# A change to a kernel

A Trainium2 kernel in Tile. Each change is traced through the code before it is run; then its result is given, and at the end why.

## The inputs

From the reference program:

~~~python
D_MODEL = 1024
BATCH = 1
SEQ = 256
DEPTH = 2
N_A_LAYERS = DEPTH // 2
N_B_LAYERS = DEPTH - N_A_LAYERS
GDN_HEADS = 8
GDN_HEAD_DIM = D_MODEL // GDN_HEADS
GDN_WIDTH = GDN_HEADS * GDN_HEAD_DIM
CONV_K = 4
GDN_CHUNK = 64
A_IN_COLS = 4 * GDN_WIDTH + 2 * GDN_HEADS
MOBA_HEADS = 8
MOBA_HEAD_DIM = D_MODEL // MOBA_HEADS
MOBA_WIDTH = MOBA_HEADS * MOBA_HEAD_DIM
MOBA_BLOCK = 256
MOBA_TOP_K = 3
MOBA_Q_CHUNK = 32
DEEPNORM_ALPHA = (2 * DEPTH) ** 0.25
DEEPNORM_BETA = (8 * DEPTH) ** -0.25
LN_EPS = 1e-5
RMS_EPS = 1e-6
kernel_name = "yoco_gated_deltanet_moba_deepnorm"
_drawn_inputs = setup_inputs
def setup_inputs(seed: int = 0) -> dict:
    key = jax.random.key(seed)
    ks = jax.random.split(key, 16)
    nrm = jax.random.normal
    f32 = jnp.float32
    x = nrm(ks[0], (BATCH, SEQ, D_MODEL), f32)
    a_w_in = nrm(ks[1], (N_A_LAYERS, D_MODEL, A_IN_COLS), f32) * D_MODEL ** -0.5
    a_conv_w = nrm(ks[2], (N_A_LAYERS, CONV_K, 3 * GDN_WIDTH), f32) * CONV_K ** -0.5
    a_A_log = jnp.log(jax.random.uniform(ks[3], (N_A_LAYERS, GDN_HEADS), f32, 1.0, 16.0))
    dt = jnp.exp(jax.random.uniform(ks[4], (N_A_LAYERS, GDN_HEADS), f32,
                                    math.log(1e-3), math.log(1e-1)))
    a_dt_bias = jnp.log(jnp.expm1(dt))
    a_norm_w = 1.0 + 0.02 * nrm(ks[5], (N_A_LAYERS, GDN_HEAD_DIM), f32)
    a_w_out = nrm(ks[6], (N_A_LAYERS, GDN_WIDTH, D_MODEL), f32) * GDN_WIDTH ** -0.5 * DEEPNORM_BETA
    a_ln_g = 1.0 + 0.02 * nrm(ks[7], (N_A_LAYERS, D_MODEL), f32)
    a_ln_b = 0.02 * nrm(ks[8], (N_A_LAYERS, D_MODEL), f32)
    b_w_kv = nrm(ks[9], (D_MODEL, 2 * MOBA_WIDTH), f32) * D_MODEL ** -0.5
    b_w_in = nrm(ks[10], (N_B_LAYERS, D_MODEL, 2 * MOBA_WIDTH), f32) * D_MODEL ** -0.5
    b_w_out = nrm(ks[11], (N_B_LAYERS, MOBA_WIDTH, D_MODEL), f32) * MOBA_WIDTH ** -0.5 * DEEPNORM_BETA
    b_ln_g = 1.0 + 0.02 * nrm(ks[12], (N_B_LAYERS, D_MODEL), f32)
    b_ln_b = 0.02 * nrm(ks[13], (N_B_LAYERS, D_MODEL), f32)
    return {"x": x, "a_w_in": a_w_in, "a_conv_w": a_conv_w, "a_A_log": a_A_log,
            "a_dt_bias": a_dt_bias, "a_norm_w": a_norm_w, "a_w_out": a_w_out,
            "a_ln_g": a_ln_g, "a_ln_b": a_ln_b, "b_w_kv": b_w_kv, "b_w_in": b_w_in,
            "b_w_out": b_w_out, "b_ln_g": b_ln_g, "b_ln_b": b_ln_b}
def setup_inputs(seed=0):
    import zlib
    import numpy as np
    out = dict(_drawn_inputs(seed))
    spreads = {}
    factors = {'a_norm_w': 8.0, 'a_ln_g': 2.864, 'a_ln_b': 2.924, 'b_ln_g': 2.884, 'b_ln_b': 2.747}
    for name, (base, spread) in spreads.items():
        noise = np.random.default_rng([zlib.crc32(name.encode()), seed]).standard_normal(out[name].shape)
        drawn = base * np.exp(spread * noise) if base else spread * noise
        out[name] = __import__('jax').numpy.asarray(drawn.astype(out[name].dtype))
    for name, factor in factors.items():
        out[name] = (out[name] * factor).astype(out[name].dtype)
    return out
~~~

## The kernel

This version passes the check below. Parts that the changes do not touch are left out, as marked.

~~~python
import numpy as np
from contextlib import ExitStack
import concourse.bacc as bacc
import concourse.bass as bass
import concourse.tile as tile
from concourse import mybir
from concourse._compat import with_exitstack
from concourse.bass_utils import run_bass_kernel_spmd
from concourse.masks import make_identity
F32 = mybir.dt.float32
F32R = mybir.dt.float32r
U8 = mybir.dt.uint8
AF = mybir.ActivationFunctionType
ALU = mybir.AluOpType
PSUM = bass.MemoryType.PSUM
DRAM = bass.MemoryType.DRAM
P = 128
T = 256
NT = T // P
D = 1024
KC = D // P
H = 8
ALPHA = 4 ** 0.25
QSCALE = P ** -0.5
RMS_EPS = 1e-6
LN_EPS = 1e-5
NEG = -1e30
NU = 9
NR = 5
NA, NB = 4, 4
RANKS = [0.5, 1.5, 4.5, 6, 8, 8]
AHEAD = 900
STEP = 1
MAXLOW = 3
R_E = 5
R_KQ, R_V, R_Z, R_INV, R_SOLVE, R_ATT, R_BZ = 5, 5, 2, 2, 2, 5, 1
INVERSE = [('gpsimd', 'p'), ('gpsimd', 'p')]
START = 650.0
WARM = 9
SPINE = ([("z", 0)] + [("kq", h) for h in range(8)] + [("v", h) for h in range(4)] + [("z", 1)]
         + [("v", h) for h in range(4, 8)] + [("z", 2), ("z", 3)])
def granules():
    g = []
    for what, i in SPINE:
        if what == "kq":
            g.append((("k", i), "a_w_in", 0, 8, 1024 + i * P, P))
            g.append((("q", i), "a_w_in", 0, 8, i * P, P))
        elif what == "v":
            g.append((("v", i), "a_w_in", 0, 8, 2048 + i * P, P))
        else:
            g.append((("z", i), "a_w_in", 0, 8, 3072 + i * 256, 256))
    def halves(name, w, c0):
        for k in range(2):
            for c in range(2):
                g.append(((name, c, k), w, 4 * k, 4, c0 + c * 512, 512))
    halves("o", "a_w_out", 0)
    for c in range(2):
        for k in range(2):
            g.append((("bv", c, k), "b_w_kv", 4 * k, 4, 1024 + c * 512, 512))
    for h in range(H):
        g.append((("bk", h), "b_w_kv", 0, 8, h * P, P))
        g.append((("bq", h), "b_w_in", 0, 8, h * P, P))
    for h in range(H):
        g.append((("bz", h), "b_w_in", 0, 8, 1024 + h * P, P))
    halves("bo", "b_w_out", 0)
    return g
# ... lines 67 to 86 left out
class Clock:
    def __init__(self, nc):
        self.t = {}
        self.wrote, self.last, self.old = {}, {}, {}
        self.dge, self.dma = 0.0, 3200.0
        self.table = None
        for name in ("tensor", "scalar", "vector", "gpsimd", "sync"):
            setattr(self, name, _Noted(getattr(nc, name), self))
    @staticmethod
    def span(ap):
        step = ap.ap[0][0]
        lo = ap.offset % step if step else ap.offset
        return lo, lo + 1 + sum((n - 1) * abs(s) for s, n in list(ap.ap)[1:])
    @staticmethod
    def size(ap):
        n = 1
        for _, m in list(ap.ap)[1:]:
            n *= m
        return n
    def ready(self, ap, eng=None):
        if not hasattr(ap, "offset"):
            ap = ap[tuple(slice(None) for _ in ap.shape)]
        lo, hi = self.span(ap)
        return max([t + self.latency(e, eng) for a, b, t, e in self.wrote.get(ap.tensor.name, ())
                    if a < hi and lo < b], default=None)
    @staticmethod
    def latency(src, dst):
        if src is None:
            return 0
        if dst == mybir.EngineType.PE:
            return 0 if src == dst else 250
        return 200 if src == mybir.EngineType.PE else 130
    def rotate(self, ring, tile, bufs):
        ring.append(tile.name)
        if len(ring) > bufs + 1:
            self.old[tile.name] = ring[-1 - bufs]
    def note(self, ins):
        outs = [o.bass_ap for o in ins.outs if hasattr(o, "bass_ap")]
        reads = [o.bass_ap for o in ins.ins if hasattr(o, "bass_ap")]
        eng = ins.engine
        start = self.t.get(eng, START)
        for r in reads:
            start = max(start, self.ready(r, eng) or 0.0)
        for o in outs:
            if o.tensor.name not in self.wrote and o.tensor.name in self.old:
                start = max(start, self.last.get(self.old[o.tensor.name], 0.0) + 150)
        n = max([self.size(a) for a in outs + reads], default=1)
        scalars = 60 * any(self.size(a) == 1 for a in reads[1:])
        src = eng
        if ins.opcode == "DMACopy":
            src = None
            soft = eng == mybir.EngineType.Pool
            self.t[eng] = start + (1040 if soft else 60)
            if not soft:
                self.dge = max(self.dge, start) + 475
                start = self.dge
            total = n * outs[0].ap[0][1] * 4
            self.dma = max(self.dma, start + 850) + total / 400
            end = self.dma + 1040
        else:
            if ins.opcode == "Matmult":
                passes = 4 if reads[0].dtype == F32 and not ins.is_transpose else 1
                m = self.size(reads[1])
                rate = 2.4 if reads[0].dtype == F32 else 2.26
                cost = max(passes * self.size(reads[0]) / rate, min(passes, 2) * m / 1.2 + 2) + 1
                if reads[0].ap[0][1] <= 32:
                    cost = 15
                cost *= 2 if start < 5800 else 1
            elif eng == mybir.EngineType.Activation:
                cost = 80 + 0.833 * n + 1.05 * scalars + 65 * (len(outs) > 1)
                func = {AF.Silu: 1, AF.Exp: 2}.get(getattr(ins, "func", None))
                if func and func != self.table:
                    self.table = func
                    cost += 1280
            elif eng == mybir.EngineType.DVE:
                psum = any(a.tensor.name.startswith("ps_") for a in reads)
                single = ins.opcode in ("TensorCopy", "TensorScalarPtr") and len(reads) - bool(scalars) == 1
                cost = 68 + scalars + n * (6 if ins.opcode == "Reciprocal" else 0.52 if single and not psum else 1.042)
            elif ins.opcode == "TensorTensor":
                cost = 155 + 1.75 * n if ins.outs[0].bass_ap.tensor.name.startswith("inv") else 800 + 190 * n
            else:
                cost = 100 + n
            end = start + cost
            self.t[eng] = end
        for o in outs:
            lo, hi = self.span(o)
            w = self.wrote.setdefault(o.tensor.name, [])
            w[:] = [e for e in w if not (lo <= e[0] and e[1] <= hi)] + [(lo, hi, end, src)]
        for a in outs + reads:
            self.last[a.tensor.name] = max(self.last.get(a.tensor.name, 0.0), end)
class _Noted:
    def __init__(self, eng, clock):
        self._eng, self._clock = eng, clock
    def __getattr__(self, name):
        f = getattr(self._eng, name)
        def call(*args, **kw):
            r = f(*args, **kw)
            self._clock.note(r.ins)
            return r
        return call
class Pipeline:
    ENGINES = {"t": mybir.EngineType.PE, "a": mybir.EngineType.Activation,
               "v": mybir.EngineType.DVE, "p": mybir.EngineType.Pool}
    def __init__(self, clock):
        self.clock, self.chains, self.n, self.ahead = clock, [], 0, AHEAD
        self.others = lambda: []
    def at(self, e):
        return self.clock.t.get(self.ENGINES[e], START)
    def now(self):
        return self.at("t")
    def there(self, ap, e):
        t = self.clock.ready(ap, self.ENGINES[e])
        return t is not None and t <= max(self.now(), self.at(e))
    def idle(self, engines):
        return all(self.at(e) <= self.now() + self.ahead for e in engines if e in "av")
    def can(self, c):
        engines, needs = c[2]
        return self.idle(engines) and all(n() if callable(n) else self.there(n, engines[0]) for n in needs)
    def add(self, gen, rank=5):
        self.n += 1
        self.chains.append([rank, self.n, ("t", ()), gen])
        self.chains.sort(key=lambda c: c[:2])
    def step(self, c):
        need = next(c[3], None)
        if need is None:
            self.chains.remove(c)
        else:
            c[2] = need
    def serve(self):
        def once():
            extra = self.others()
            for c in list(self.chains) + [None]:
                while extra and (c is None or extra[0][0] <= c[0]):
                    _, can, do = extra.pop(0)
                    if can:
                        do()
                        return True
                if c is not None and self.can(c):
                    self.step(c)
                    return True
            return False
        while once():
            pass
    def run(self, steps):
        for _ in steps:
            self.serve()
    def wait(self, until):
        start = self.now()
        while not until():
            self.serve()
            if until():
                break
            self.clock.t[self.ENGINES["t"]] = self.now() + 40
            if self.now() > start + 1e5:
                raise RuntimeError("the chains wait for each other")
    def operands(self, *aps):
        self.wait(lambda: all(self.there(a, "t") for a in aps))
@with_exitstack
def body(ctx, tc, x, xt, cst_in, w0, wp, a_ln_g, a_ln_b, b_ln_g, b_ln_b, out):
    ctx.enter_context(tc.manual_schedule())
    nc = Clock(tc.nc)
    pipe = Pipeline(nc)
    rings, ended = {}, set()
    def rot(pool, shape, dtype, tag, name, bufs):
        assert tag in ("raw", "hi", "lo") or free(tag)(), (tag, name)
        t = pool.tile(shape, dtype, tag=tag, name=name, bufs=bufs)
        nc.rotate(rings.setdefault(tag, [bufs]), t, bufs)
        return t
    def free(tag, n=1):
        def test():
            ring = rings.get(tag, [9])
            last = len(ring) - ring[0]
            return all(ring[i] in ended for i in range(max(1, last), max(1, last + n)))
        return test
    def end(*tiles):
        ended.update(getattr(t, "tensor", t).name for t in tiles)
    cst = ctx.enter_context(tc.tile_pool(name="cst", bufs=1))
    act = ctx.enter_context(tc.tile_pool(name="act", bufs=1))
    tmp = ctx.enter_context(tc.tile_pool(name="tmp", bufs=2))
    wraw = ctx.enter_context(tc.tile_pool(name="wraw", bufs=NR))
    whl = ctx.enter_context(tc.tile_pool(name="whl", bufs=NU))
    dram = ctx.enter_context(tc.tile_pool(name="scr", bufs=1, space=DRAM))
    psA = ctx.enter_context(tc.tile_pool(name="psA", bufs=NA, space=PSUM))
    psB = ctx.enter_context(tc.tile_pool(name="psB", bufs=NB, space=PSUM))
    def f32(ap):
        return ap.bitcast(F32)
    def bank(shape, name):
        return rot(psB, [P] + shape, F32, "b", name, NB)
    def acc(name):
        ring = rings.get("a", [9])
        old = ring[-NA] if len(ring) > NA else None
        pipe.wait(lambda: free("a")() and (old is None or nc.last[old] + 150 <= pipe.now() + 50))
        return rot(psA, [P, 512], F32, "a", name, NA)
    def small(name, shape=(P, NT, H)):
        return cst.tile(list(shape), F32, name=name)
    specs, idx = [], {}
    for key, _, _, nk, _, n in granules():
        idx[key] = len(specs)
        specs.append((nk, n))
    units = [(j, s) for j, (nk, n) in enumerate(specs) for s in range(0, nk * n, 1024)]
    first = {}
    for u, (j, s) in enumerate(units):
        first.setdefault(j, u)
    raws, hls, lows_due = {}, {}, []
    n_raw, n_split, n_used = [2], [3], [0]
    def load_raw():
        u = n_raw[0]
        raws[u] = rot(wraw, [P, 1024], F32, "raw", f"raw{u}", NR)
        n_raw[0] += 1
        for c in [slice(0, 512), slice(512, 1024)] if u == 2 else [slice(0, 1024)]:
            nc.sync.dma_start(raws[u][:, c], wp[u - 2][:, c])
    def high():
        u = n_split[0]
        n = specs[units[u][0]][1]
        n_split[0] += 1
        hi = rot(whl, [P, 1024], F32R, "hi", f"hi{u}", NU)
        lo = rot(whl, [P, 1024], F32R, "lo", f"lo{u}", NU)
        hls[u] = [w.rearrange("p (k n) -> p k n", n=n) for w in (hi, lo)]
        nc.scalar.copy(hi, raws[u])
        lows_due.append((u, hi, lo))
    def low():
        u, hi, lo = lows_due.pop(0)
        nc.vector.tensor_sub(lo, raws.pop(u), f32(hi))
        if n_raw[0] < len(units):
            load_raw()
    def rank(u):
        d = u - n_used[0]
        return RANKS[min(d, len(RANKS) - 1)]
    def splits():
        r = []
        if lows_due:
            u, hi, _ = lows_due[0]
            r.append((rank(u), pipe.idle("v") and pipe.there(hi, "v"), low))
        u = n_split[0]
        if u < min(len(units), n_used[0] + NU) and len(lows_due) < MAXLOW:
            free = u < NU + 2 or nc.last[hls[u - NU][1].tensor.name] <= max(pipe.now(), pipe.at("a"))
            r.append((rank(u) + 0.1, free and pipe.idle("a") and pipe.there(raws[u], "a"), high))
        return sorted(r, key=lambda e: e[0])
    class Granule:
        def __init__(self, key):
            self.j = idx[key]
        def __getitem__(self, k):
            n = specs[self.j][1]
            u, k = first[self.j] + k * n // 1024, k % (1024 // n)
            pipe.wait(lambda: n_split[0] - len(lows_due) > u)
            return [w[:, k, :] for w in hls[u]]
    class Chunks:
        def __init__(self, w, kcs):
            self.w, self.kcs = w, kcs
        def __getitem__(self, i):
            return self.w[self.kcs[i]]
    def release(key):
        j = idx[key]
        n_used[0] = max(n_used[0], max(u + 1 for u in range(len(units)) if units[u][0] == j))
    def proj_fm(ps, w, th, tl):
        for kc in range(KC):
            wh, wl = w[kc]
            pipe.operands(wh, wl, th[:, kc, :], tl[:, kc, :])
            nc.tensor.matmul(ps, wh, th[:, kc, :], start=(kc == 0), stop=False)
            nc.tensor.matmul(ps, wh, tl[:, kc, :], start=False, stop=False)
            nc.tensor.matmul(ps, wl, th[:, kc, :], start=False, stop=(kc == KC - 1))
            if kc % STEP == STEP - 1:
                yield
    def proj_tm(ps, w, kcs, t, th, tl, start, stop):
        sl = slice(t * P, (t + 1) * P)
        for i, kc in enumerate(kcs):
            wh, wl = w[i]
            pipe.operands(wh, wl, th[:, kc, sl], tl[:, kc, sl])
            last = i == len(kcs) - 1
            nc.tensor.matmul(ps, th[:, kc, sl], wh, start=(start and i == 0), stop=False)
            nc.tensor.matmul(ps, th[:, kc, sl], wl, start=False, stop=False)
            nc.tensor.matmul(ps, tl[:, kc, sl], wh, start=False, stop=(stop and last))
            if last or i % STEP == STEP - 1:
                yield
    x_sb = act.tile([P, KC, T], F32, tag="x", name="x_sb")
    zraw = act.tile([P, KC, 272], F32, tag="ME", name="zraw")
    xv = x[0].rearrange("(t p) d -> p t d", p=P)
    cst_sb = cst.tile([P, 113], F32, name="cst_sb")
# ... lines 365 to 367 left out
    pieces = [slice(0, 1), slice(1, 2), slice(2, 3), slice(3, 5), slice(5, 7), slice(7, 8)]
# ... lines 369 to 375 left out
    ones = cst.tile([P, P], F32, name="ones")
    nc.vector.memset(ones, 1.0)
    warm = cst.tile([P, 1], F32, name="warm")
    nc.scalar.activation(warm, ones[:, 0:1], AF.Exp)
    ps_warm = acc("ps_warm")
    def keep_warm(n):
        for _ in range(n):
            nc.tensor.matmul(ps_warm[:, 0:P], ones, ones, start=True, stop=True)
    keep_warm(WARM)
    end(ps_warm)
    ident = cst.tile([P, P], F32, name="ident")
    make_identity(tc.nc, ident)
    ups = cst.tile([P, P], F32, name="ups")
    nc.gpsimd.affine_select(ups, ones, pattern=[[1, P]], compare_op=ALU.is_ge, fill=0.0,
                            base=0, channel_multiplier=-1)
    lows = cst.tile([P, P], F32, name="lows")
    nc.gpsimd.affine_select(lows, ones, pattern=[[-1, P]], compare_op=ALU.is_gt, fill=0.0,
                            base=0, channel_multiplier=1)
    qmask = cst.tile([P, T], F32, name="qmask")
    nc.gpsimd.memset(qmask, 0.0)
    nc.gpsimd.affine_select(qmask[:, P:T], qmask[:, 0:P], pattern=[[-1, P]], compare_op=ALU.is_ge,
                            fill=NEG, base=0, channel_multiplier=1)
    half = cst.tile([P, 16], F32, name="half")
    nc.gpsimd.memset(half, 0.5)
    nhalf = cst.tile([P, 16], F32, name="nhalf")
    nc.gpsimd.memset(nhalf, -0.5)
    mf = cst.tile([P, 4, 16], F32, name="mf")
    for op, base, sign in ((ALU.is_ge, -16, 1), (ALU.is_ge, 31, -1)):
        nc.gpsimd.affine_select(mf, ones[:, 0:64].rearrange("p (a b) -> p a b", a=4) if sign > 0 else mf,
                                pattern=[[-32 * sign, 4], [0, 16]], compare_op=op, fill=0.0,
                                base=base, channel_multiplier=sign)
    for k in range(3):
        nc.gpsimd.tensor_add(mf[:, 3, :], mf[:, 3, :], mf[:, k, :])
    m32 = cst.tile([P, 1, 32], U8, name="m32")
    nc.gpsimd.memset(m32, 0)
    nc.gpsimd.tensor_copy(m32[:, 0, 0:16], mf[:, 3, :])
    blocks = [slice(32 * b, 32 * b + 32) for b in range(4)]
    XI = [cst.tile([P, 8, 32], F32, name=f"XI{g}") for g in range(2)]
    for b in blocks:
        for g in range(2):
            nc.gpsimd.tensor_copy(XI[g][b], ident[b, b].unsqueeze(1).to_broadcast([32, 8, 32]))
    xh = act.tile([P, KC, T], F32R, tag="xh", name="xh")
    xl = act.tile([P, KC, T], F32R, tag="xl", name="xl")
    def x_part(hi, lo, raw):
        yield "a", [raw]
        nc.scalar.copy(hi, raw)
        yield "v", [hi]
        nc.vector.tensor_sub(lo, raw, f32(hi))
    for k in pieces:
        pipe.add(x_part(xh[:, k], xl[:, k], x_sb[:, k]), 0)
    def first_split():
        for c in (slice(0, 512), slice(512, 1024)):
            yield from x_part(first_hl[0][:, c], first_hl[1][:, c], raws[2][:, c])
        raws.pop(2)
        load_raw()
    first_hl = [rot(whl, [P, 1024], F32R, w, f"{w}2", NU) for w in ("hi", "lo")]
    hls[2] = [w.rearrange("p (k n) -> p k n", n=P) for w in first_hl]
    pipe.add(first_split(), 0.5)
    pipe.others = splits
    ME = act.tile([P, H, 2, 384], F32, tag="ME", name="ME")
    M = [ME[:, h, 0, :] for h in range(H)]
    E = [ME[:, h, 1, :] for h in range(H)]
    beta = small("beta")
    bag = cst.tile([P, NT, 16], F32, name="bag")
    gcs = cst.tile([P, 3, H], F32, name="gcs")
    nnw = cst.tile([P, 1], F32, name="nnw")
    n_E, n_D, n_ba = [0], [0], [0]
    def taps():
        yield "v", [cst_sb]
        nc.vector.tensor_scalar_mul(nnw, cw[:, 96:97], -1.0)
# ... lines 446 to 471 left out
        ps = bank([512], "ps_gc")
# ... lines 473 to 484 left out
        ps = bank([NT, P], "ps_gb")
# ... lines 486 to 500 left out
    def conv(ps, ft, dst, then=None):
        yield "a", [ps, cst_sb, free("cv")]
        cv = rot(tmp, [P, T], F32, "cv", "cv", 6)
        nc.scalar.activation(cv, ps, AF.Copy, scale=cw[:, 72 + ft:73 + ft])
# ... lines 505 to 519 left out
    kq = [act.tile([P, 4, 2, T], F32, tag=f"kq{i}", name=f"kq{i}") for i in range(2)]
# ... lines 521 to 524 left out
    md = dram.tile([2, 8, P + 1, P], F32, name="md")
    td = dram.tile([2, 2, 8, 8, 16, 16], F32, name="td")
    def fl(a):
        return a.rearrange("p h t -> p (h t)")
    def kq_head(h):
        for i, nm in enumerate("kq"):
            ps = acc("ps_kq")
            yield from proj_fm(ps[:, 0:T], Granule((nm, h)), xh, xl)
            release((nm, h))
            dst = kq[h // 4][:, h % 4, i, :]
            pipe.add(conv(ps[:, 0:T], h + (8 if i == 0 else 0), dst, gs_head(h) if i else None), R_KQ)
    def gs_head(h):
# ... lines 537 to 550 left out
        for t, gt in enumerate((g0, g1)):
# ... lines 552 to 554 left out
            end(jk)
            nc.vector.tensor_tensor_reduce(jk, gt[:, 0, 0:P], ident, op0=ALU.mult, op1=ALU.add,
                                           accum_out=ssk[:, h, t:t + 1], scale=1.0, scalar=0.0)
        cn = cneg[:, h, :]
# ... lines 559 to 566 left out
            w = sl.stop - sl.start
            nc.vector.scalar_tensor_tensor(ME[:, h, :, sl], gt[:, :, 0:w], cn[:, t:t + 1],
                                           E[h][:, sl].unsqueeze(1).to_broadcast([P, 2, w]),
                                           op0=ALU.mult, op1=ALU.mult)
        end(g0, g1)
        yield "p", [M[h]]
        dst = md[h // 4].rearrange("(t h) j i -> h j t i", t=NT)[h % 4, 0:P]
        nc.gpsimd.dma_start(dst, bass.AP(tensor=M[h].tensor, offset=M[h].offset,
                                         ap=[M[h].ap[0], [256, 2], [1, P]]))
        n_md[h // 4] += 1
        if n_md[h // 4] == 4:
            pipe.add(inverse(h // 4), R_INV)
    n_md = [0, 0]
    n_gs = [0]
    TR = {}
    n_inv = [0, 0]
    def inverse(grp):
        inv = act.tile([64, 4, 16, 16], F32, tag="ag" if grp == 0 else "ab", name=f"inv{grp}")
        mb, tr, prod = inv[:, 0], inv[:, 1:3], inv[:, 3]
        blk = md[grp, 0, 0:16, 0:16]
        nc.gpsimd.dma_start(mb, bass.AP(tensor=blk.tensor, offset=blk.offset,
                                        ap=[[16 * (P + 1), 64]] + list(blk.ap)))
        nc.gpsimd.tensor_tensor(fl(nk)[:, 8 * grp:8 * grp + 8], fl(ssk)[:, 8 * grp:8 * grp + 8],
                                half[:, 0:8], op=ALU.pow)
        n_gs[0] += 1
        T = act.tile([P, 2048], F32, tag=f"kq{grp}", name=f"TR{grp}")
        nc.gpsimd.memset(T, 0.0)
        RR = TR[grp] = T[:, 0:1024].rearrange("p (q c) -> p q c", q=8)
        TC = T[:, 1024:1536].rearrange("p (w q c) -> p w q c", w=2, q=8)
        T64 = T[0:64, 1536:2048].rearrange("p (q c) -> p q c", q=8)
        t16 = tr[:, 0]
        nc.gpsimd.memset(t16, 0.0)
        nc.gpsimd.memset(t16.rearrange("p a b -> p (a b)")[:, 0::17], 1.0)
        eng, e = INVERSE[grp]
        eng = getattr(nc, eng)
        yield e, [inv]
        for j in range(15):
            m, r = 15 - j, j + 1
            eng.tensor_mul(prod[:, 0:m, 0:r], mb[:, j, r:16].unsqueeze(2).to_broadcast([64, m, r]),
                           t16[:, j, 0:r].unsqueeze(1).to_broadcast([64, m, r]))
            eng.tensor_add(t16[:, r:16, 0:r], t16[:, r:16, 0:r], prod[:, 0:m, 0:r])
            if j in (4, 9):
                yield e, [t16]
        eng.tensor_copy(tr[:, 1], t16.rearrange("p a b -> p b a"))
        yield "p", [inv]
        nc.gpsimd.dma_start(td[grp].rearrange("w q b r c -> (q b) w (r c)"),
                            tr.rearrange("p w r c -> p w (r c)"))
        yield "p", [td[grp]]
        for b in range(8):
            nc.sync.dma_start(TC.rearrange("p w q c -> p (w q) c")[16 * b:16 * b + 16, :, 16 * (b % 2):16 * (b % 2) + 16],
                              td[grp].rearrange("w q b r c -> b r (w q) c")[b])
        def ms(q):
            return M[4 * grp + q % 4][:, 256 * (q // 4):256 * (q // 4) + P]
        b0, b1, b2, b3 = blocks
        hi, lo = slice(0, 64), slice(64, P)
        yield "t", [TC, free("b")]
        ps = bank([8, 32], "ps_x")
        for q in range(8):
            for b in blocks:
                nc.tensor.matmul(ps[b, q, :], ms(q)[b, b], TC[b, 0, q, :], start=True, stop=True)
        yield "v", [ps, XI[grp]]
        nc.vector.copy_predicated(XI[grp], m32.to_broadcast([P, 8, 32]), ps)
        end(ps)
        yield "t", [XI[grp], free("b")]
        ps = bank([2, 8, 32], "ps_y")
        for q in range(8):
            for b in blocks:
                nc.tensor.matmul(ps[b, 0, q, :], TC[b, 1, q, :], XI[grp][b, q, :], start=True, stop=True)
            for b in blocks:
                nc.tensor.matmul(ps[b, 1, q, :], XI[grp][b, q, :], TC[b, 1, q, :], start=True, stop=True)
        yield "a", [ps]
        nc.scalar.copy(TC, ps)
        end(ps)
        yield "t", [TC, free("b")]
        for b in blocks:
            nc.gpsimd.tensor_copy(RR[b, :, b], TC[b, 1])
            if b.start < 64:
                nc.gpsimd.tensor_copy(T64[b, :, b], TC[b, 0])
        ps = bank([8, 32], "ps_x5")
        for q in range(8):
            for r, c in ((b1, b0), (b3, b2)):
                nc.tensor.matmul(ps[r, q, :], ms(q)[c, r], TC[c, 0, q, :], start=True, stop=True)
        yield "a", [ps, free("X")]
        X = rot(tmp, [P, 8, 32], F32, "X", "X5", 2)
        for r in (b1, b3):
            nc.scalar.copy(X[r], ps[r])
        end(ps)
        yield "t", [X, free("b")]
        ps = bank([2, 8, 32], "ps_y5")
        for q in range(8):
            nc.tensor.matmul(ps[b1, 0, q, :], TC[b1, 1, q, :], X[b1, q, :], start=True, stop=True)
            for r, c in ((b1, b0), (b3, b2)):
                nc.tensor.matmul(ps[c, 1, q, :], X[r, q, :], TC[r, 1, q, :], start=True, stop=True)
        end(X)
        yield "v", [ps]
        nc.vector.tensor_copy(T64[b1, :, b0], ps[b1, 0])
        nc.vector.tensor_copy(RR[b2, :, b3], ps[b2, 1])
        nc.scalar.copy(RR[b0, :, b1], ps[b0, 1])
        end(ps)
        yield "t", [T64, free("b")]
        ps = bank([8, 64], "ps_x6")
        for q in range(8):
            nc.tensor.matmul(ps[lo, q, :], ms(q)[hi, lo], T64[:, q, :], start=True, stop=True)
        yield "a", [ps, free("X")]
        X = rot(tmp, [P, 8, 64], F32, "X", "X6", 2)
        nc.scalar.copy(X[lo], ps[lo])
        end(ps)
        yield "t", [X[lo], RR, free("b")]
        ps = bank([8, 64], "ps_y6")
        for q in range(8):
            nc.tensor.matmul(ps[hi, q, :], X[lo, q, :], RR[lo, q, lo], start=True, stop=True)
        end(X)
        yield "v", [ps]
        nc.vector.tensor_copy(RR[hi, :, lo], ps[hi])
        end(ps)
        n_inv[grp] = 1
        yield from solve(grp)
    W = act.tile([P, 2, NT, 4, P], F32, tag="W", name="W")
    n_v = [0, 0]
    def v_head(h):
        ps = acc("ps_v")
        yield from proj_fm(ps[:, 0:T], Granule(("v", h)), xh, xl)
        release(("v", h))
        pipe.add(v_rest(h, ps[:, 0:T]), R_V)
    def v_rest(h, ps):
        vt = yield from conv(ps, 16 + h, None)
        yield "t", [vt, lambda: n_gs[0] > h // 4, free("b")]
        ps = bank([NT, P], "ps_vt")
        for t in range(NT):
            nc.tensor.transpose(ps[:, t, :], vt[:, t * P:(t + 1) * P], ident)
        end(vt)
        yield "a", [ps, nk[:, h, :]]
        for t in range(NT):
            nc.scalar.activation(W[:, h // 4, t, h % 4, :], ps[:, t, :], AF.Copy, scale=nk[:, h, t:t + 1])
        end(ps)
        n_v[h // 4] += 1
    zs = act.tile([P, NT, D], F32, tag="x", name="zs")
    def z_tile(c, t):
        ps = acc("ps_z")
        yield from proj_tm(ps[:, 0:256], Granule(("z", c)), range(KC), t, xh, xl, True, True)
        if t:
            release(("z", c))
        pipe.add(z_rest(ps, c, t), R_Z)
    def z_rest(ps, c, t):
        yield "a", [ps[:, 0:256], lambda: n_E[0] == H]
        nc.scalar.activation(zs[:, t, c * 256:(c + 1) * 256], ps[:, 0:256], AF.Silu)
        end(ps)
    sso = small("sso", (P, H, NT))
    eq = small("eq", (P, H, NT))
    rs = small("rs", (P, NT, H))
    o_hl = {}
    n_ro = [0]
    n_s3 = [0, 0]
    n_og = [[0, 0], [0, 0]]
    def solve(grp):
        RR = TR[grp]
        Wg = W[:, grp]
        hs = range(4 * grp, 4 * grp + 4)
        nw = nnw
        yield "v", []
        nc.vector.tensor_scalar(fl(eq)[:, 8 * grp:8 * grp + 8], fl(ssq)[:, 8 * grp:8 * grp + 8],
                                RMS_EPS, RMS_EPS * P, op0=ALU.add, op1=ALU.mult)
        yield "t", [RR[:, 0:4], Wg[:, 0], lambda: n_v[grp] == 4, free("Z"), free("b")]
        Z = rot(tmp, [P, 2, 4, P], F32, "Z", "Z", 1)
        o_hl[grp] = act.tile([P, 4, 2, T], F32R, tag=f"kq{grp}", name=f"o{grp}")
        ps = bank([4, P], "ps_s1")
        for i in range(4):
            nc.tensor.matmul(ps[:, i, :], RR[:, i, :], Wg[:, 0, i, :], start=True, stop=True)
        yield "a", [ps]
        nc.scalar.copy(Z[:, 0], ps)
        end(ps)
        yield "t", [Z[:, 0], free("b")]
        ps = bank([4, P], "ps_s2")
        for i, h in enumerate(hs):
            nc.tensor.matmul(ps[:, i, :], M[h][:, P:2 * P], Z[:, 0, i, :], start=True, stop=True)
        pipe.add(read_out(grp, 0, hs, Wg, Z, nw), R_SOLVE)
        yield "v", [ps]
        nc.vector.tensor_add(Wg[:, 1], ps, Wg[:, 1])
        end(ps)
        yield "t", [Wg[:, 1], free("b")]
        ps = bank([4, P], "ps_s3")
        for i in range(4):
            nc.tensor.matmul(ps[:, i, :], RR[:, 4 + i, :], Wg[:, 1, i, :], start=True, stop=True)
        n_s3[grp] = 1
        yield "a", [ps]
        nc.scalar.copy(Z[:, 1], ps)
        end(ps)
        yield from read_out(grp, 1, hs, Wg, Z, nw)
    def read_out(grp, t, hs, Wg, Z, nw):
        yield "t", [Z[:, t], free("b"), lambda: n_og[grp][0] or not t]
        ps = bank([4, P], "ps_o")
        for i, h in enumerate(hs):
            if t == 0:
                nc.tensor.matmul(ps[:, i, :], E[h][:, 0:P], Z[:, 0, i, :], start=True, stop=True)
            else:
                nc.tensor.matmul(ps[:, i, :], E[h][:, P:2 * P], Z[:, 0, i, :], start=True, stop=False)
                nc.tensor.matmul(ps[:, i, :], E[h][:, 2 * P:], Z[:, 1, i, :], start=False, stop=True)
        n_ro[0] += 1
        if t:
            end(Z)
        yield "a", [ps]
        for i, h in enumerate(hs):
            jk = rot(tmp, [P, P], F32, "jk2", "jk2", 4)
            end(jk)
            nc.scalar.activation(jk, ps[:, i, :], AF.Square, accum_out=sso[:, h, t:t + 1])
        a = rs[:, t, 4 * grp:4 * grp + 4]
        yield "v", [sso[:, h, t:t + 1] for h in hs] + [eq]
        nc.vector.scalar_tensor_tensor(a, sso[:, 4 * grp:4 * grp + 4, t], 1.0 / P, eq[:, 4 * grp:4 * grp + 4, t],
                                       op0=ALU.mult, op1=ALU.add)
        nc.gpsimd.tensor_tensor(a, a, nhalf[:, 0:4], op=ALU.pow)
        yield "v", [a, free("og")]
        og = rot(tmp, [P, 4, P], F32, "og", "og", 2)
        for i, h in enumerate(hs):
            nc.vector.scalar_tensor_tensor(og[:, i, :], ps[:, i, :], rs[:, t, h:h + 1],
                                           zs[:, t, h * P:(h + 1) * P], op0=ALU.mult, op1=ALU.mult)
        end(ps)
        yield "t", [og, free("b")]
        ps = bank([4, P], "ps_og")
        for i in range(4):
            nc.tensor.transpose(ps[:, i, :], og[:, i, :], ident)
        end(og)
        yield "a", [ps, lambda: n_s3[grp]]
        dh, dl = (o_hl[grp][:, :, w, t * P:(t + 1) * P] for w in range(2))
        nc.scalar.activation(dh, ps, AF.Copy, scale=nw)
        nc.vector.scalar_tensor_tensor(dl, ps, nw, f32(dh), op0=ALU.mult, op1=ALU.subtract)
        end(ps)
        n_og[grp][t] = 1
    def z_first():
        ps = [acc("ps_z")[:, 0:272] for _ in range(NT)]
        for kc in range(KC):
            for t in range(NT):
                xs = x_sb[:, kc, t * P:(t + 1) * P]
                pipe.operands(xs, zraw[:, kc])
                nc.tensor.matmul(ps[t], xs, zraw[:, kc], start=(kc == 0), stop=(kc == KC - 1))
            yield
        release(("z", 0))
        pipe.add(gates(ps), 0)
        for t in range(NT):
            pipe.add(z_keep(ps[t], t), 1)
    def z_keep(ps, t):
        z = zs[:, t, 0:256]
        yield "a", [ps[:, 0:256]]
        nc.scalar.copy(z, ps[:, 0:256])
        yield "a", [lambda: n_ba[0] == NT]
        end(ps)
        yield "a", [z, lambda: n_E[0] == H]
        nc.scalar.activation(z, z, AF.Silu)
    pipe.add(taps(), 3)
    pipe.run(z_first())
    for what, i in SPINE[1:]:
        if what == "kq":
            pipe.run(kq_head(i))
        elif what == "v":
            pipe.run(v_head(i))
        else:
            for t in range(NT):
                pipe.run(z_tile(i, t))
    def out_half(name, k, ps, t, c, th, tl):
        key = (name, c, k)
        yield from proj_tm(ps[t, c], Granule(key), range(4), t, th, tl, k == 0, k == 1)
        if t:
            release(key)
    def ln(ps, cuts, res, t, dst, done, n=None):
        yield "v", [lambda: len(late)]
        r, dst = late[res][:, t, :], late[dst][:, t, :]
        st = rot(tmp, [P, 4, 6], F32, "st", "st", 4)
        mv = rot(tmp, [P, 3], F32, "mv", "mv", 4)
        for i, (p, c) in enumerate(ps):
            yield "v", [lambda: n is None or i < n[0], p, r[:, c]]
            nc.vector.scalar_tensor_tensor(r[:, c], r[:, c], ALPHA, p, op0=ALU.mult, op1=ALU.add)
            end(p)
            yield "v", [r[:, c]]
            nc.vector.bn_stats(st[:, i, :], r[:, c])
        yield "v", [st[:, 0:len(ps), :]]
        nc.vector.bn_aggr(mv[:, 0:2], st[:, 0:len(ps), :])
        nc.vector.tensor_scalar_add(mv[:, 2:3], mv[:, 1:2], LN_EPS)
        nc.gpsimd.tensor_tensor(mv[:, 2:3], mv[:, 2:3], nhalf[:, 0:1], op=ALU.pow)
        for i in range(len(cuts) + 1):
            if i < len(cuts):
                c = cuts[i]
                yield "v", [mv[:, 0:2], late["g"]]
                nc.vector.scalar_tensor_tensor(r[:, c], r[:, c], mv[:, 0:1], late["g"][:, c],
                                               op0=ALU.subtract, op1=ALU.mult)
            if i:
                c = cuts[i - 1]
                yield "v", [mv[:, 2:3], late["b"]]
                nc.vector.scalar_tensor_tensor(dst[:, c], r[:, c], mv[:, 2:3], late["b"][:, c],
                                               op0=ALU.mult, op1=ALU.add)
                pipe.add(done(c), 1)
    halfs = [slice(0, 512), slice(512, 1024)]
    ps_y = {}
    pipe.wait(lambda: sum(n_og[0]) == 2)
    class Heads:
        def __init__(self, w):
            self.w = w
        def __getitem__(self, i):
            _, kc, sl = i
            return o_hl[self.g][:, kc, self.w, sl]
    oh, ol = Heads(0), Heads(1)
    oh.g = ol.g = 0
    for c in range(2):
        for t in range(NT):
            ps_y[t, c] = acc("ps_y")
            pipe.run(out_half("o", 0, ps_y, t, c, oh, ol))
    late = {}
    def late_tiles():
        yield "p", [lambda: n_ro[0] == 4]
        tile = act.tile([P, 3, 2048], F32, tag="ME", name="late")
        for i, nm in enumerate(("res", "y")):
            late[nm] = tile[:, i, :].rearrange("p (t d) -> p t d", t=NT)
        late["ot"] = tile[:, 2, :].rearrange("p (h t) -> p h t", h=H)
        late["x1"] = act.tile([P, NT, D], F32, tag="W", name="x1")
        nc.sync.dma_start(late["res"], xv)
        late["g"] = act.tile([P, D], F32, tag="ag", name="ag")
        late["b"] = act.tile([P, D], F32, tag="ab", name="ab")
        nc.sync.dma_start(late["g"], a_ln_g.to_broadcast([P, D]))
        nc.sync.dma_start(late["b"], a_ln_b.to_broadcast([P, D]))
    pipe.add(late_tiles(), 0)
    pipe.wait(lambda: n_og[1][0])
    x1h = act.tile([P, KC, T], F32R, tag="xh", name="x1h")
    x1l = act.tile([P, KC, T], F32R, tag="xl", name="x1l")
    n_x1 = [0]
    def x1_done(t):
        def done(c):
            x1 = late["x1"]
            yield "t", [x1[:, t, c], free("b")]
            ps = bank([4, P], "ps_t1")
            for k in range(4):
                kk = c.start // P + k
                nc.tensor.transpose(ps[:, k, :], x1[:, t, kk * P:(kk + 1) * P], ident)
            yield "a", [ps]
            dh, dl = (w[:, c.start // P:c.stop // P, t * P:(t + 1) * P] for w in (x1h, x1l))
            nc.scalar.copy(dh, ps)
            nc.vector.tensor_sub(dl, ps, f32(dh))
            end(ps)
            n_x1[0] += 1
        return done
    oh.g = ol.g = 1
    for t in range(NT):
        pipe.wait(lambda: n_og[1][t])
        for c in range(2):
            pipe.run(out_half("o", 1, ps_y, t, c, oh, ol))
        pipe.add(ln([(ps_y[t, c], halfs[c]) for c in range(2)], halfs, "res", t, "x1", x1_done(t)), 2 + t)
    V = act.tile([P, NT, D], F32, tag="x", name="V")
    def bv(t, c):
        ps = acc("ps_bv")
        for k in range(2):
            yield from proj_tm(ps, Granule(("bv", c, k)), range(4 * k, 4 * k + 4), t, x1h, x1l, k == 0, k == 1)
            if t:
                release(("bv", c, k))
        pipe.add(bv_rest(ps, t, c), R_Z)
    def bv_rest(ps, t, c):
        yield "a", [ps]
        nc.scalar.copy(V[:, t, c * 512:(c + 1) * 512], ps)
        end(ps)
    n_ot, n_ex = [0] * H, [0]
    def b_head(h):
        ps = acc("ps_bkq").rearrange("p (i t) -> p i t", i=2)
        for i, nm in enumerate(("bk", "bq")):
            yield from proj_fm(ps[:, i, :], Granule((nm, h)), x1h, x1l)
            release((nm, h))
        pipe.add(attn(h, ps), R_ATT)
    def attn(h, ps):
        yield "a", [ps, free("X")]
# ... lines 931 to 937 left out
        end(kqb)
        yield "v", [s, free("og"), free("mx")]
        sm = rot(tmp, [P, 3, P], F32, "og", "sm", 2)
        mx = rot(tmp, [P, 2, 3], F32, "mx", "mx", 2)
        sl = (slice(0, 1), slice(1, 3))
        for t, m in enumerate((qmask[:, P:T], qmask)):
            nc.vector.tensor_tensor_reduce(sm[:, sl[t], :].rearrange("p a b -> p (a b)"),
                                           s[:, sl[t], :].rearrange("p a b -> p (a b)"), m,
                                           op0=ALU.add, op1=ALU.max, accum_out=mx[:, t, 0:1],
                                           scale=1.0, scalar=0.0)
        nc.vector.tensor_scalar_mul(mx[:, :, 1], mx[:, :, 0], -QSCALE)
# ... lines 949 to 965 left out
        PT = rot(tmp, [P, 3, P], F32, "PT", "PT", 2)
# ... lines 967 to 977 left out
    o2 = [act.tile([P, 4, 2, T], F32R, tag=f"kq{g}", name=f"o2{g}") for g in range(2)]
    n_o2 = [0]
    def bz(h):
        ps = acc("ps_bz")
        yield from proj_fm(ps[:, 0:T], Granule(("bz", h)), x1h, x1l)
        release(("bz", h))
        pipe.add(bz_rest(h, ps), R_BZ)
# ... lines 985 to 997 left out
    for t in range(NT):
        need = 2 * t + 2
        pipe.wait(lambda: n_x1[0] >= need)
        for c in range(2):
            pipe.run(bv(t, c))
    for h in range(H):
        pipe.run(b_head(h))
    late["g"] = act.tile([P, D], F32, tag="ag", name="bg")
    late["b"] = act.tile([P, D], F32, tag="ab", name="bb")
# ... lines 1007 to 1010 left out
    def y_done(t):
        def done(c):
            yield "p", [late["y"][:, t, c]]
            nc.sync.dma_start(out[0, t * P:(t + 1) * P, c], late["y"][:, t, c])
        return done
    pipe.wait(lambda: n_o2[0] >= 4)
    o_hl.update({0: o2[0], 1: o2[1]})
    oh.g = ol.g = 0
    ps_y = {}
# ... lines 1020 to 1022 left out
    def out_part(ps, k, t, cols):
        c, lo = cols.start // 512, cols.start % 512
        w = Granule(("bo", c, k))
        w = [[g[:, lo:lo + cols.stop - cols.start] for g in w[kc]] for kc in range(4)]
        oh.g = ol.g = k
        yield from proj_tm(ps, w, range(4), t, oh, ol, k == 0, k == 1)
    ps_y = [acc("ps_y2") for _ in range(2)]
    for k in range(2):
        pipe.wait(lambda: n_o2[0] >= 4 * k + 4)
        for c in range(2):
            pipe.run(out_part(ps_y[c], k, 0, halfs[c]))
    pipe.add(ln([(ps_y[c], halfs[c]) for c in range(2)], halfs, "x1", 0, "y", y_done(0)), 3)
    ps_y = [acc("ps_y2"), acc("ps_y2")[:, 0:256], acc("ps_y2")[:, 0:256]]
    pipe.add(ln([(ps_y[i], ends[i]) for i in range(3)], cuts, "x1", 1, "y", y_done(1), n_y), 2)
    pipe.ahead = 200
    for i in range(3):
        for k in range(2):
            pipe.run(out_part(ps_y[i], k, 1, ends[i]))
        n_y[0] += 1
    pipe.wait(lambda: not pipe.chains)
ORDER = ["x", "xt", "cst", "w0", "wp", "a_ln_g", "a_ln_b", "b_ln_g", "b_ln_b"]
def kernel(**inputs):
    laid = packed(inputs)
    arrays = {f"in_{n}_dram": np.ascontiguousarray(laid[n]) for n in ORDER}
    nc = bacc.Bacc("TRN2", target_bir_lowering=False, num_devices=1)
    aps = [nc.dram_tensor(f"in_{n}_dram", laid[n].shape, mybir.dt.from_np(laid[n].dtype),
                          kind="ExternalInput").ap() for n in ORDER]
    out = nc.dram_tensor("out_0_dram", (1, T, D), F32, kind="ExternalOutput").ap()
    with tile.TileContext(nc) as tc:
        body(tc, *aps, out)
    r = run_bass_kernel_spmd(nc, [arrays], core_ids=[0])
    return r.results[0]["out_0_dram"]
~~~

## The check

Each version is built for the chip and then run in the instruction-level simulator with its race detector on. The run must end, and the outputs must be finite and agree with the reference within bounds. A version can fail by a data race, a semaphore race, a deadlock, NaN or inf, wrong values, a read of memory that it has not written, or a refusal by the build. The simulator fills memory that was never written with NaN and refuses most reads of bytes that still belong to an earlier tile. Tile gives a tile its slot at its first write; tiles of one tag take their slots in the order in which the code first writes them, while other ready work may be reordered; a deadlock over slots is found when the kernel is built.

## Change 1, to the kernel above

~~~diff
--- before.py
+++ after.py
@@ -35,6 +35,7 @@
 R_E = 5
 R_KQ, R_V, R_Z, R_INV, R_SOLVE, R_ATT, R_BZ = 5, 5, 2, 2, 2, 5, 1
 INVERSE = [('gpsimd', 'p'), ('gpsimd', 'p')]
+LOW_P, LOW_V = 2000, 1200
 START = 650.0
 WARM = 9
 SPINE = ([("z", 0)] + [("kq", h) for h in range(8)] + [("v", h) for h in range(4)] + [("z", 1)]
@@ -163,7 +164,7 @@
                 single = ins.opcode in ("TensorCopy", "TensorScalarPtr") and len(reads) - bool(scalars) == 1
                 cost = 68 + scalars + n * (6 if ins.opcode == "Reciprocal" else 0.52 if single and not psum else 1.042)
             elif ins.opcode == "TensorTensor":
-                cost = 155 + 1.75 * n if ins.outs[0].bass_ap.tensor.name.startswith("inv") else 800 + 190 * n
+                cost = 155 + 1.75 * n if n > 16 or ins.outs[0].bass_ap.tensor.name.startswith("inv") else 800 + 190 * n
             else:
                 cost = 100 + n
             end = start + cost
@@ -279,6 +280,7 @@
         return rot(psA, [P, 512], F32, "a", name, NA)
     def small(name, shape=(P, NT, H)):
         return cst.tile(list(shape), F32, name=name)
+    n_md = [0, 0]
     specs, idx = [], {}
     for key, _, _, nk, _, n in granules():
         idx[key] = len(specs)
@@ -306,9 +308,12 @@
         lows_due.append((u, hi, lo))
     def low():
         u, hi, lo = lows_due.pop(0)
-        nc.vector.tensor_sub(lo, raws.pop(u), f32(hi))
+        eng = nc.gpsimd if spare() else nc.vector
+        eng.tensor_sub(lo, raws.pop(u), f32(hi))
         if n_raw[0] < len(units):
             load_raw()
+    def spare():
+        return n_split[0] > 4 and sum(n_md) < 3 and pipe.at("p") + LOW_P < pipe.at("v") + LOW_V
     def rank(u):
         d = u - n_used[0]
         return RANKS[min(d, len(RANKS) - 1)]
@@ -316,7 +321,7 @@
         r = []
         if lows_due:
             u, hi, _ = lows_due[0]
-            r.append((rank(u), pipe.idle("v") and pipe.there(hi, "v"), low))
+            r.append((rank(u), (spare() or pipe.idle("v")) and pipe.there(hi, "v"), low))
         u = n_split[0]
         if u < min(len(units), n_used[0] + NU) and len(lows_due) < MAXLOW:
             free = u < NU + 2 or nc.last[hls[u - NU][1].tensor.name] <= max(pipe.now(), pipe.at("a"))
@@ -421,6 +426,8 @@
         nc.scalar.copy(hi, raw)
         yield "v", [hi]
         nc.vector.tensor_sub(lo, raw, f32(hi))
+        n_x[0] += raw.tensor.name == x_sb.tensor.name
+    n_x = [0]
     for k in pieces:
         pipe.add(x_part(xh[:, k], xl[:, k], x_sb[:, k]), 0)
     def first_split():
@@ -576,16 +583,12 @@
         n_md[h // 4] += 1
         if n_md[h // 4] == 4:
             pipe.add(inverse(h // 4), R_INV)
-    n_md = [0, 0]
     n_gs = [0]
     TR = {}
     n_inv = [0, 0]
     def inverse(grp):
         inv = act.tile([64, 4, 16, 16], F32, tag="ag" if grp == 0 else "ab", name=f"inv{grp}")
         mb, tr, prod = inv[:, 0], inv[:, 1:3], inv[:, 3]
-        blk = md[grp, 0, 0:16, 0:16]
-        nc.gpsimd.dma_start(mb, bass.AP(tensor=blk.tensor, offset=blk.offset,
-                                        ap=[[16 * (P + 1), 64]] + list(blk.ap)))
         nc.gpsimd.tensor_tensor(fl(nk)[:, 8 * grp:8 * grp + 8], fl(ssk)[:, 8 * grp:8 * grp + 8],
                                 half[:, 0:8], op=ALU.pow)
         n_gs[0] += 1
@@ -597,6 +600,9 @@
         t16 = tr[:, 0]
         nc.gpsimd.memset(t16, 0.0)
         nc.gpsimd.memset(t16.rearrange("p a b -> p (a b)")[:, 0::17], 1.0)
+        blk = md[grp, 0, 0:16, 0:16]
+        nc.gpsimd.dma_start(mb, bass.AP(tensor=blk.tensor, offset=blk.offset,
+                                        ap=[[16 * (P + 1), 64]] + list(blk.ap)))
         eng, e = INVERSE[grp]
         eng = getattr(nc, eng)
         yield e, [inv]
@@ -609,11 +615,12 @@
                 yield e, [t16]
         eng.tensor_copy(tr[:, 1], t16.rearrange("p a b -> p b a"))
         yield "p", [inv]
-        nc.gpsimd.dma_start(td[grp].rearrange("w q b r c -> (q b) w (r c)"),
-                            tr.rearrange("p w r c -> p w (r c)"))
+        nc.sync.dma_start(td[grp].rearrange("w q b r c -> (q b) w (r c)"),
+                          tr.rearrange("p w r c -> p w (r c)"))
         yield "p", [td[grp]]
         for b in range(8):
-            nc.sync.dma_start(TC.rearrange("p w q c -> p (w q) c")[16 * b:16 * b + 16, :, 16 * (b % 2):16 * (b % 2) + 16],
+            eng = nc.gpsimd if b % 3 == 2 else nc.sync
+            eng.dma_start(TC.rearrange("p w q c -> p (w q) c")[16 * b:16 * b + 16, :, 16 * (b % 2):16 * (b % 2) + 16],
                               td[grp].rearrange("w q b r c -> b r (w q) c")[b])
         def ms(q):
             return M[4 * grp + q % 4][:, 256 * (q // 4):256 * (q // 4) + P]
@@ -639,9 +646,9 @@
         end(ps)
         yield "t", [TC, free("b")]
         for b in blocks:
-            nc.gpsimd.tensor_copy(RR[b, :, b], TC[b, 1])
+            nc.vector.tensor_copy(RR[b, :, b], TC[b, 1])
             if b.start < 64:
-                nc.gpsimd.tensor_copy(T64[b, :, b], TC[b, 0])
+                nc.vector.tensor_copy(T64[b, :, b], TC[b, 0])
         ps = bank([8, 32], "ps_x5")
         for q in range(8):
             for r, c in ((b1, b0), (b3, b2)):
@@ -805,7 +812,7 @@
             pipe.add(z_keep(ps[t], t), 1)
     def z_keep(ps, t):
         z = zs[:, t, 0:256]
-        yield "a", [ps[:, 0:256]]
+        yield "a", [ps[:, 0:256], lambda: n_x[0] == len(pieces)]
         nc.scalar.copy(z, ps[:, 0:256])
         yield "a", [lambda: n_ba[0] == NT]
         end(ps)
@@ -902,11 +909,13 @@
             n_x1[0] += 1
         return done
     oh.g = ol.g = 1
+    n_yo = [[0], [0]]
     for t in range(NT):
         pipe.wait(lambda: n_og[1][t])
+        pipe.add(ln([(ps_y[t, c], halfs[c]) for c in range(2)], halfs, "res", t, "x1", x1_done(t), n_yo[t]), 2 + t)
         for c in range(2):
             pipe.run(out_half("o", 1, ps_y, t, c, oh, ol))
-        pipe.add(ln([(ps_y[t, c], halfs[c]) for c in range(2)], halfs, "res", t, "x1", x1_done(t)), 2 + t)
+            n_yo[t][0] += 1
     V = act.tile([P, NT, D], F32, tag="x", name="V")
     def bv(t, c):
         ps = acc("ps_bv")
~~~

### Trace

1. Hunks in order.
- `LOW_P, LOW_V`: two numbers for the host-side clock.
- `Clock.note`: a GpSimd `TensorTensor` with `n > 16` now costs `155 + 1.75 * n`. Emission order only, apart from the engine that `spare()` picks by this clock for `low()`'s `tensor_sub`.
- `n_md` is defined earlier.
- `low()`: `tensor_sub(lo, raw, f32(hi))` may run on GpSimd. Tags "raw", "hi", "lo"; `lo` is `[P, 1024]` F32R.
- `splits()`: `low` is also eligible when `spare()`.
- `x_part`: counter `n_x`.
- `inverse`: the `md` to `mb` DMA moves below the `nk` pow and the three memsets. Tile `inv`, tags "ag"/"ab"; `T`, tag `kq{grp}`.
- The `tr` to `td` DMA goes from the GpSimd queue to the sync queue.
- `td` to `TC` DMAs: some go to GpSimd.
- `RR`, `T64` block copies: GpSimd to VectorE.
- `z_keep`: first yield also needs `n_x[0] == len(pieces)`. Tag "x".
- First `ln` is added before the k=1 out-projection, gated by `n_yo[t]`. PSUM tag "a", `late`.

2. When does `spare()` hold? `n_split` starts at 3 and `high()` raises it, so `n_split[0] > 4` holds after units 3 and 4 were split. `sum(n_md) < 3` holds until the third head's `md` DMA. The last term is `at("p") + 800 < at("v")`. Before the first `gs_head`, the printed GpSimd work is the masks, each cheaper under the new cost: `tensor_add(mf...)` has n = 16 and keeps 800 + 190·16. VectorE carries x splits, lows and conv work, and `idle` lets it run 900 ahead of PE. So VectorE being 800 ahead of GpSimd is likely at some point in heads 0 to 2. The exact times depend on left-out `conv` and `gates`.

3. Is the GpSimd `tensor_sub` legal? Inputs `raws[u]` and `f32(hi)` are fp32 in SBUF, 128 partitions from 0; no PSUM operand. The output `lo` is F32R. The Trainium skill does not say whether GpSimd may write float32r; it mentions float32r only for matmuls and DMA casts. This point stays open. Data order: `hi` written by `nc.scalar.copy(hi, raws[u])`, `raws[u]` by the sync DMA; both are tile dependencies, and `load_raw()` after it reuses a slot whose release depends on this read. `lo` tiles are still first written in `lows_due.pop(0)` order.

4. `n_x`. `raw.tensor.name == x_sb.tensor.name` adds 1 for each of the six `pieces`; `first_split` passes `raws[2]`, which adds 0. `n_x` is defined before any chain steps, since `pipe.add` only stores the generator. Why it matters: `zs` shares tag "x" with `x_sb`, bufs 1. `nc.scalar.copy(z, ...)` is the first write of `zs` and needs every reader of `x_sb` done. The readers are the `z_first` matmuls, all emitted before `z_keep` is added, and the six `x_part` pairs. With `n_x[0] == 6`, the last `tensor_sub` of those is already emitted, so no `x_sb` reader sits behind the copy on ScalarE. The condition is always reachable: rank 0 chains need only their DMAs.

5. Moved `mb` DMA. The first write of `inv` becomes `memset(t16, 0.0)`; "ag"/"ab" have no earlier tile, so the slot is free. `memset(T, 0.0)` needs the slot of `kq[grp]`, whose readers belong to the four `gs_head` runs already emitted when `n_md == 4`. The DMA writes `inv[:, 0]`, disjoint from `t16 = inv[:, 1]`. `yield e, [inv]` still follows it, and `tensor_mul` reads `mb` after. The source `md` was written by the four head DMAs before `inverse` was added.

6. `td` DMAs. `tr` is fp32 into fp32 DRAM, no cast, so the sync queue is allowed. The Trainium skill, DMA: Bandwidth & Descriptors, says a DMA reading what another wrote needs the completion semaphore, not the same queue; `td` is a pool tile, so Tile supplies that wait. b = 2, 5 go to GpSimd, b = 0, 1, 3, 4, 6, 7 to sync. Destinations: partitions 16b to 16b+16, columns 16·(b%2); all disjoint, all after `memset(T)`. The name `eng` is rebound after its last compute use, `eng.tensor_copy(tr[:, 1], ...)`.

7. VectorE copies `RR[b, :, b] <- TC[b, 1]`: one SBUF input, 32 partitions starting at 0, 32, 64, 96, source and destination in different columns of `T` (0:1024 against 1024:1536). `T64[b, :, b]` for b0, b1 lies in 1536:2048. The quadrant hang in the Trainium skill, VectorE: DVE Perf Modes, needs an instruction whose two SBUF inputs start in different quadrants; these have one, and the printed VectorE work with two SBUF inputs starts both at partition 0. `TC` was written by `nc.scalar.copy(TC, ps)` just before.

8. Early `ln`. First yield needs `len(late)`; `late_tiles` fills all keys in one step once `n_ro[0] == 4`. Can that stall? `n_ro` reaches 4 at group 1's t=1 read-out, which needs `n_og[1][0]` and `Z[:, 1]`, not `ln`. `ln` allocates only "st" and "mv" tiles, bufs 4, four uses in total.

9. Gate `i < n[0]`. The lambda reads `i` at test time; the generator is suspended inside the loop, so `i` is current. For t=0: `n_yo[0]` is 0 during `out_half` c=0, and `serve()` runs after each yield, so i=0 is refused; after `pipe.run` returns it is 1, the `stop=True` matmul already emitted. i=1 waits for 2. Without the gate, `there(p)` would pass on the k=0 partial sum; the gate closes that. The second yield in the loop, `[r[:, c]]`, needs no gate. `n_yo[t]` is passed as the list object, so t=1 has its own counter.

10. PSUM. `ps_y[0,0]`, `[1,0]`, `[0,1]`, `[1,1]` hold the four "a" slots, one bank each. VectorE reading `ps_y[0,0]` while PE writes `ps_y[0,1]` touches another bank. `end(p)` comes earlier, and `acc("ps_bv")` waits on `free("a")`, which checks the oldest names in the ring. Accumulation k=0 then k=1 is unchanged.

11. `x1h`/`x1l` and `x1`. `done(c)` needs both halves' statistics, so for t=0 it comes after both k=1 projections of t=0, as before. `xh` readers (z, v, kq projections and the `tensor_sub` of `x_part`) are all emitted. `x1` on tag "W": readers of `W` end at the `ps_s3` matmuls of group 1, before `n_ro` reaches 4. `res` on tag "ME" waits for the `E` reads, emitted at the same point.

12. Left-out lines of `conv`, `gates`, `decay`, `gs_head` and `attn` see a changed emission order; their guards are not visible.

13. Weighing. No printed access loses its order, and the new counters close the two slot and partial-sum hazards. The riskiest new access is the GpSimd write into the F32R `lo` tile: its ordering is closed by the tile dependencies on `hi` and `raws[u]`, its legality is not settled by the printed lines. Second is a slot deadlock from the reshuffled order, guarded for tag "x" by `n_x[0] == len(pieces)`. Forecast: a pass, with a refusal by the build the likeliest alternative.

Verdict before the run: it passes the check (chance of passing: 62 in 100).

### Result

The version read memory that it had not written, or went out of bounds.

~~~text
RuntimeError: Attempt to read data for sbuf tensor zs_176 (id: 42) accessed memory that's potentially conflicting with
  - x_sb_80 (line 366, id: 6)
~~~

## Trying a fix

The message says that a read of `zs_176` met bytes still owned by `x_sb_80`: both have tag "x", so part of `zs` was read before any write of it. Besides the Silu in `z_keep`, which follows its own copy, the printed reader of `zs` is `read_out`, whose multiply takes `zs[:, t, h * P:(h + 1) * P]`. Its yields name `a` and `free("og")`, never `zs`. `SPINE` puts ("z", 1) after v3, and ("z", 2), ("z", 3) after v7, so only emission order placed `z_rest` first. The moved DMAs and copies of `inverse` likely let `solve` overtake it. A repair can count finished Silus per group and tile: `there` accepts partial overlap and the raw copy of `z_keep`. Waiting before `ps_o` holds no bank.

~~~diff
--- before.py
+++ after.py
@@ -718,4 +718,5 @@
         yield "a", [ps[:, 0:256], lambda: n_E[0] == H]
         nc.scalar.activation(zs[:, t, c * 256:(c + 1) * 256], ps[:, 0:256], AF.Silu)
+        n_z[c // 2][t] += 1
         end(ps)
     sso = small("sso", (P, H, NT))
@@ -725,4 +726,5 @@
     n_ro = [0]
     n_s3 = [0, 0]
+    n_z = [[0, 0], [0, 0]]
     n_og = [[0, 0], [0, 0]]
     def solve(grp):
@@ -761,5 +763,5 @@
         yield from read_out(grp, 1, hs, Wg, Z, nw)
     def read_out(grp, t, hs, Wg, Z, nw):
-        yield "t", [Z[:, t], free("b"), lambda: n_og[grp][0] or not t]
+        yield "t", [Z[:, t], free("b"), lambda: n_og[grp][0] or not t, lambda: n_z[grp][t] == 2]
         ps = bank([4, P], "ps_o")
         for i, h in enumerate(hs):
@@ -819,4 +821,5 @@
         yield "a", [z, lambda: n_E[0] == H]
         nc.scalar.activation(z, z, AF.Silu)
+        n_z[0][t] += 1
     pipe.add(taps(), 3)
     pipe.run(z_first())
~~~

Each group reads two 256-column pieces of `zs` per tile, so `n_z[grp][t]` reaches exactly 2 when both Silus are emitted, and the multiply then follows written bytes. No new tile is added. The waiting `read_out` holds `Z` but no new PSUM bank; the z chains need neither `Z` nor tag "b", so no printed cycle arises. The remaining risk is a second unguarded order, perhaps in left-out lines such as those of `attn`. Chance of passing: 80 in 100.

The patched version passed the check.

The run confirms that the read of `zs` needed its writers emitted first, not which line upset the order; the patched version was not run on a chip. It cures the fault but adds more order than needed: the `ps_o` matmuls and `AF.Square`, which read no `zs`, wait too. The same need at `yield "v", [a, free("og")]` would also put the multiply after its writers, but would hold the `ps_o` bank during the wait. The z chains also wait for `n_E[0] == H`, which left-out lines raise, so that no cycle arises there rests on the run. That `inverse` let `solve` overtake is a guess.

## Why change 1 failed

Tile draws dependencies from the access history in emission order, so a read emitted before its writer gets no wait on that writer. These lines also stand in the passing kernel, where only the host clock's emission order protected them. Which hunk altered that order, and which group's read came too early, are not shown. A chip would likely multiply by leftover x values instead of Silu(z) (not run).

The trace in hindsight. No step visited the `zs` read in `read_out`. Step 4 checked the slot hand-over on tag "x" ("needs every reader of `x_sb` done") but only the first write of `zs`, not who writes each chunk before it is read. Step 1's "Emission order only" is right for the cost change, apart from the engine that `spare()` picks by the same clock, but no step asked which printed reads that order alone protects; step 12 looked for exposed guards only in left-out lines.

Step 13's "No printed access loses its order" was false: a yield need not list all that its step reads.

Step 2's "each cheaper under the new cost" is false too: the new cost touches only a `TensorTensor` with `n > 16`, and the mask work is `memset`, `affine_select`, `tensor_copy` and a 16-element `tensor_add`, so none of it gets cheaper. The access that step 13 called riskiest, GpSimd writing F32R `lo`, stays in the patched version, which the build did not refuse; whether `spare()` ever chose it is not shown, and its result on a chip is not run.

To carry over. In a kernel whose emission order comes from a host-side clock, any change that can shift that order, such as one to costs, engines, ranks or the place of a line, calls for checking, for each read of a tile that another chain writes, that a yield's needs or the code's own order put the writer first. Look first at tiles written in pieces by other chains that reuse an earlier tile's tag.
